# A change to a kernel

A Trainium2 kernel in raw Bass. Each change is traced through the code before it is run; then its result is given, and at the end why.

## The inputs

From the reference program:

~~~python
D_MODEL = 1024
BATCH = 1
SEQ = 256
DEPTH = 2
N_HEADS = 8
HEAD_DIM = 64
QK_WIDTH = 2 * N_HEADS * HEAD_DIM
V_WIDTH = N_HEADS * 2 * HEAD_DIM
Q_BLOCK = 128
ATTN_SCALE = HEAD_DIM ** -0.5
CONV_WIDTH = 31
D_FF = 3584
N_EXPERTS = 8
TOP_K = 2
PLE_DIM = 256
N_EVEN = (DEPTH + 1) // 2
N_ODD = DEPTH // 2
NORM_EPS = 1e-6
LN_EPS = 1e-5
kernel_name = 'hybrid_diffattn_conformer_moe_ple'
~~~

The reference program's inputs, by name, type and shape:

~~~text
x: float32 [1, 256, 1024]
p: float32 [2, 1, 256, 256]
mix_norm_g: float32 [2, 1024]
ffn_norm_g: float32 [2, 1024]
attn_w_qkv: float32 [1, 1024, 3072]
attn_w_o: float32 [1, 1024, 1024]
attn_g_q: float32 [1, 2, 64]
attn_g_k: float32 [1, 2, 64]
attn_lam_q1: float32 [1, 64]
attn_lam_k1: float32 [1, 64]
attn_lam_q2: float32 [1, 64]
attn_lam_k2: float32 [1, 64]
attn_g_sub: float32 [1, 128]
conv_w_pw1: float32 [1, 1024, 2048]
conv_b_pw1: float32 [1, 2048]
conv_w_dw: float32 [1, 31, 1024]
conv_b_dw: float32 [1, 1024]
conv_ln_g: float32 [1, 1024]
conv_ln_b: float32 [1, 1024]
conv_w_pw2: float32 [1, 1024, 1024]
conv_b_pw2: float32 [1, 1024]
ffn_w_gate: float32 [1, 1024, 3584]
ffn_w_up: float32 [1, 1024, 3584]
ffn_w_down: float32 [1, 3584, 1024]
moe_w_router: float32 [1, 1024, 8]
moe_b_router: float32 [1, 8]
moe_w_gate: float32 [1, 8, 1024, 3584]
moe_w_up: float32 [1, 8, 1024, 3584]
moe_w_down: float32 [1, 8, 3584, 1024]
ple_w_proj: float32 [2, 256, 1024]
ple_norm_g: float32 [2, 1024]
ple_gate_norm_g: float32 [2, 1024]
ple_w_gate: float32 [2, 1024, 1024]
~~~

## The kernel

This version passes the check below. Parts that the changes do not touch are left out, as marked.

~~~python
from contextlib import ExitStack
import concourse.bass as bass
from concourse import mybir
F32 = mybir.dt.float32
F32R = mybir.dt.float32r
I32 = mybir.dt.int32
ACT = mybir.ActivationFunctionType
ALU = mybir.AluOpType
AX = mybir.AxisListType.X
P = 128
CW = 512
UNIT = 2 * CW
# ... lines 13 to 15 left out
CG = 32
RING = 14
SPLIT = 4
def program(nc, x, p, mix_norm_g, ffn_norm_g, attn_w_qkv, attn_w_o, attn_g_q, attn_g_k,
# ... lines 20 to 24 left out
    _, S, D = x.shape
    T = S // P
    KT = D // P
# ... lines 28 to 35 left out
    LIGHT = P // 2
    HW = CW // 2
    GW = 2 * CW
    GROUPS = 4
    EXTRA = P // 4
    QW = HW // 2
    NQ = 4
    BIG = P + EXTRA
# ... lines 44 to 65 left out
    with ExitStack() as ctx:
# ... lines 67 to 90 left out
        xel, sgl, hTl, selTl = overlay(
            ("extra_act", [P, KT, EXTRA], F32), ("extra_silu", [P, HW], F32), ("extra_hidden_T", [P, 2, P], F32),
            ("extra_one_hot_T", [P, S], F32))
        pnat1, pTlo1 = overlay(("p_rows_1", [P, T, 2 * P], F32), ("p_T_lo_1", [P, 2, S], F32R))
        sb("late_region", [P, 2 * HW + KT * EXTRA + S])
        hhi, = overlay(("h_rows_hi", [P, T, D], F32R))
# ... lines 97 to 101 left out
        xehi, xelo, hlo = overlay(("job_act_hi", [P, KT, P], F32R), ("job_act_lo", [P, KT, P], F32R),
# ... lines 103 to 106 left out
        sg, hid, hThi, hTlo, ysb, sel, selg, selT = overlay(
# ... lines 108 to 111 left out
        _, hTf, _, selgl, _, hidl, sell = overlay(
# ... lines 113 to 115 left out
            ("extra_hidden", [P, HW], F32), ("extra_one_hot", [P, T, EXTRA], F32R))
# ... lines 117 to 120 left out
        sg_row, hid_row, hThi_row, hTlo_row = row_of(sg), row_of(hid), row_of(hThi), row_of(hTlo)
# ... lines 122 to 139 left out
        ps = ctx.enter_context(nc.psum_tensor("psum", [P, 8, CW], F32))
# ... lines 141 to 253 left out
        yl_done = sem("extra_y_done")
# ... lines 255 to 266 left out
        sc_ready = sem("scatter_ready")
# ... lines 268 to 272 left out
        def row_tile(f, s):
            if s == 3:
                return slice(f * P, (f + 1) * P)
            at = f // 2 * 2 * P
            return slice(at + f % 2, at + 2 * P, 2)
# ... lines 278 to 302 left out
            def step(self, ins):
                self.wait(self.add(ins))
# ... lines 305 to 314 left out
        def _(sp):
# ... lines 316 to 325 left out
            def feed_forward(first, wg, wu, wd, j=None, proj=None):
                def rows(at, s):
# ... lines 328 to 331 left out
                for s in range(STEPS):
                    columns(at, wg, s, j)
                    at += 2
                    if s:
                        rows(at, s - 1)
# ... lines 337 to 342 left out
                rows(at, STEPS - 1)
            def shifted_copies():
                sp.wait_ge(lo_done, U_PW1 + 6)
                sp.wait_ge(glu_done, 1)
                shift(sp, slice(0, 4), range(4), x4_in[0])
                sp.wait_ge(lo_done, U_PW1 + 10)
                sp.wait_ge(glu_done, 2)
                shift(sp, slice(4, 6), range(0, 2), x4_in[1])
                shift(sp, slice(6, 8), range(0, 2), x4_in[2])
                sp.wait_ge(conv4_used, KT)
            def expert(first, wg, wu, wd, j=None):
# ... lines 354 to 359 left out
                def rows(s):
# ... lines 361 to 364 left out
                for s in range(3):
                    wide(GATE[s], wg, s)
                    if s:
                        rows(s - 1)
# ... lines 369 to 371 left out
                rows(2)
                rows(3)
# ... lines 374 to 401 left out
            expert(U_MOE // 2, *weights_of(slice(1, 2)), 1)
# ... lines 403 to 415 left out
        def _(pool):
# ... lines 417 to 443 left out
            pool.dma_start(ysb[:, :], ffn_norm_g[1:2, :].broadcast_to([P, D])).then_inc(g_in, 16)
            pool.wait_ge(sc_ready, 8)
            embedding_inputs(1)
        @block.tensor
        def _(pe):
# ... lines 449 to 454 left out
            def linear_unit(u, i, banks, tiles, j=None, ah=ahi, al=alo):
                wait_unit(u, j)
                s = u % SPLIT
                for k in range(2):
                    kt = 2 * i + k
                    cols = slice(k * CW, (k + 1) * CW)
                    for t in range(tiles):
                        rows = slice(t * P, (t + 1) * P)
                        last = three(ps[:, banks + t, :], ah[:, kt, rows], al[:, kt, rows],
                                     whi[:, s, cols], wlo[:, s, cols], kt == 0, kt == KT - 1)
                last.then_inc(unit_used, 1)
            def transpose_half(src, half, banks=4):
                for b in range(2):
                    bank = banks + 2 * half + b
                    for k in range(2):
                        for t in range(T):
                            kt = 4 * half + 2 * b + k
                            at = k * S + t * P
                            last = pe.transpose(ps[:, bank, at:at + P], src[:, t, kt * P:(kt + 1) * P],
# ... lines 474 to 495 left out
            def down(u, n, s, tiles, j, i, side=lambda place: None):
                pe.wait_ge(hTlo_done, after(n, STEPS, i))
                for i in range(4):
                    half = i // 2
                    wait_unit(u + i, j)
                    for k in range(2):
                        kt = 2 * (i % 2) + k
                        cols = slice(k * CW, (k + 1) * CW)
# ... lines 504 to 565 left out
            def scores(h):
# ... lines 567 to 570 left out
                heads = [slice(c * HD, (c + 1) * HD) for c in range(2)]
                b = 2 * (h % 2)
                for c, rows in enumerate(heads):
                    pe.matmul(ps[:, b + c, 0:P], qT[rows, h, 0:P], kT[rows, h, 0:P],
                              start=True, stop=False, skip_group_check=True)
                for c, rows in enumerate(heads):
                    pe.matmul(ps[:, b + c, P:3 * P], qT[rows, h, P:S], kT[rows, h, 0:S],
                              start=False, stop=False, skip_group_check=True)
                for c in range(2):
                    blocks = ps[:, b + c, :].rearrange("p (k n) -> p k n", n=P)[:, 0:4:2, :]
                    last = pe.matmul(blocks, ident_r[:, :], mask_r[:, :].unsqueeze(1).broadcast_to([P, 2, P]),
                                     start=False, stop=True, skip_group_check=True)
                last.then_inc(s_ready, 1)
            def head_out(h):
# ... lines 585 to 587 left out
                b, e = 6 + h % 2, slice(h * P, (h + 1) * P)
# ... lines 589 to 613 left out
            def p_transpose(i, bank):
                pe.wait_ge(p_in, 32 + 16 * i)
                for k in range(2):
                    for t in range(T):
                        last = pe.transpose(ps[:, bank, k * S + t * P:k * S + (t + 1) * P],
                                            (pnat, pnat1)[i][:, t, k * P:(k + 1) * P], ident[:, :])
                last.then_inc(pT_ready, 1)
            def p_project(u, j, i, banks=0):
                pe.wait_ge(pTlo_done, i + 1)
                for k in range(2):
                    wait_unit(u + k, j)
                    s = (u + k) % SPLIT
                    for t in range(T):
                        if j is None and k == 0 and t == 1:
                            pe.wait_ge(hTlo_done, STEPS)
                        for half in range(2):
                            rows, cols = slice(t * P, (t + 1) * P), slice(half * CW, (half + 1) * CW)
                            last = three(ps[:, banks + 2 * t + half, :], (pThi, pThi1)[i][:, k, rows],
                                         (pTlo, pTlo1)[i][:, k, rows],
# ... lines 633 to 655 left out
            for c in range(4):
                pe.wait_ge(chunk_free, C_PW1 + c - 1)
                for i in range(4):
# ... lines 659 to 662 left out
                    for k in range(2):
                        kt = 2 * i + k
                        for b in range(4):
                            cols = slice(k * CW + b * P, k * CW + (b + 1) * P)
                            bank, at = 2 * (c % 2) + b // 2, (b % 2) * S
                            last = three(ps[:, bank, at:at + S], whi[:, u % SPLIT, cols],
                                         wlo[:, u % SPLIT, cols], ahi[:, kt, :], alo[:, kt, :],
                                         kt == 0 and b % 2 == 0, kt == KT - 1, skip_group_check=True)
                    last.then_inc(unit_used, 1)
                    if c == 0 and i == 1:
                        x_transpose(3, 1)
                if c == 0:
                    pe.wait_ge(rdiag_done, 1)
                    for t in range(T):
                        last = pe.matmul(ps[:, 4, t * P:(t + 1) * P], ones[:, :],
                                         xn[:, 0, S + t * P:S + (t + 1) * P], start=True, stop=True)
                    last.then_inc(rbc_ready, 1)
            for ch in range(KT):
                pe.wait_ge(x4_in[max(ch // 2 - 1, 0)], 16 * 16)
                pe.wait_ge(w4_done, ch + 1)
                if ch >= 4:
                    pe.wait_ge(convp_done, ch - 3)
                for k in range(TAPG):
                    for g in range(4):
                        rows = slice(g * CG, (g + 1) * CG)
                        last = pe.matmul(ps[rows, 4 + ch % 4, 0:S], w4(ch)[:, k, rows],
                                         x4[:, ch, g, 4 * k:4 * k + S], start=k == 0, stop=k == TAPG - 1)
                last.then_inc(conv4_used, 1)
            pe.wait_ge(glu_done, 2)
            for ch in range(KT):
                pe.wait_ge(convp_done, ch + 1)
                last = pe.matmul(ps[:, 0, 0:S], ones[:, :], cy[:, ch, :], start=ch == 0, stop=ch == KT - 1)
            last.then_inc(mean_ready, 1)
            for b in range(KT):
                pe.wait_ge(csq_done, b // 4 + 1)
                last = pe.matmul(ps[:, 3, 0:S], ones[:, :], csq[:, b, :], start=b == 0, stop=b == KT - 1)
            last.then_inc(var_ready, 1)
            linear(U_PW2, C_PW2, NO, 5, update=4)
            x_transpose(4, 1)
            for t in range(T):
                rows = slice(t * P, (t + 1) * P)
                for kt in range(KT):
                    pe.wait_ge(alo_done, 24 + kt // 2 + 1)
                    for a in (ahi, alo):
                        last = pe.matmul(ps[:, 0, 2 * t * NE:2 * (t + 1) * NE], a[:, kt, rows], wr2[:, kt, :],
                                         start=kt == 0 and a is ahi, stop=kt == KT - 1 and a is alo)
            last.then_inc(log_ready, 1)
            pe.wait_ge(rm_done, 1)
            m = small[:, 112:128].rearrange("p (t e) -> p t e", t=T)
            pe.matmul(ps[:, 1, 0:NE], upper[:, :], m[:, 0, :], start=True, stop=True)
            pe.matmul(ps[:, 1, NE:2 * NE], ones[:, :], m[:, 0, :], start=True, stop=False)
            pe.matmul(ps[:, 1, NE:2 * NE], upper[:, :], m[:, 1, :], start=False, stop=True)
# ... lines 715 to 746 stand in the diff
                    return after(GROUPS + n, GROUPS, j)
                def wait_raw(u):
                    slot = (u // 2) % RING
                    pe.wait_ge(piece_in[slot], after(16 * (u // 2 // RING + 1), 16 * (JOB // 2 // RING), j))
                def wide_unit(u, lhs, bank, first, last):
                    wait_raw(u)
                    for half in range(2):
                        ins = pe.matmul(ps[halves[half], bank, :], lhs, raw(u)[:, half * CW:(half + 1) * CW],
                                        start=first, stop=last)
                    ins.then_inc(lo_done, 1)
                def narrow_unit(u, i, bank):
                    wait_raw(u)
                    for k in range(2):
                        for half in range(2):
                            at = k * CW + half * HW
                            ins = pe.matmul(ps[halves[half], bank, 0:HW], xe[:, 2 * i + k, :], raw(u)[:, at:at + HW],
                                            start=i + k == 0, stop=i == 3 and k == 1)
                    ins.then_inc(lo_done, 1)
                def light_linear(unit, s, bank, middle=None):
                    for i in range(UNITS[s]):
                        if s < 3:
                            wide_unit(first + unit + i, xe[:, i, :], bank, i == 0, i == KT - 1)
                        else:
                            narrow_unit(first + unit + i, i, bank)
                        if i == 1 and middle is not None:
                            light_transpose(middle)
                def light_transpose(s):
                    pe.wait_ge(gh_done, step(s + 1))
                    for f in range(UNITS[s] // 2):
                        last = pe.transpose(ps[:, 2, f * P:(f + 1) * P], hid_row[:, row_tile(f, s)], ident[:, :])
                    last.then_inc(ghT_ready, 1)
                def light_down(s):
                    pe.wait_ge(ghThi_done, step(s + 1))
                    per = UNITS[s] // 2
                    for kt in range(UNITS[s]):
                        wide_unit(first + DOWN[s] + kt, hTf[:, kt % per, halves[kt // per]], 3,
                                  s == 0 and kt == 0, s == 3 and kt == UNITS[3] - 1)
                if last_job:
                    p_transpose(1, 7)
                    pe.wait_ge(sc_done, 4 * j + 4)
                    p_project(U_PROJ1, j, 1, 4)
                else:
                    pe.sem_inc(unit_used, JOB)
                pe.wait_ge(xe_done, j + 2)
                for s in range(GROUPS):
                    pe.wait_ge(gsilu_done, step(s))
                    if s == 2 and last_job:
                        pe.wait_ge(selT_done, j + 1)
                    light_linear(GATE[s], s, 0, s - 1 if s else None)
                    if s == 0:
                        pe.wait_ge(sc_done, 4 * j + 4)
                    if s in (1, 2):
                        light_down(s - 1)
                    if s == 1:
                        select_transpose(j, 2 if last_job else 6)
                    light_linear(UP[s], s, 1)
# ... lines 803 to 809 stand in the diff
                    t, half = (n % 2, n // 2) if last_job else (n // 2, n % 2)
                    pe.matmul(ps[:, n if last_job else (4, 5, 3, 2)[n], :], selT[halves[half], t * P:(t + 1) * P],
                              ysb[halves[half], 0:CW], start=True, stop=True).then_inc(sc_ready, 1)
            def small_job(j):
                def step(n):
                    return after(GROUPS + n, GROUPS, j)
                def wide_unit(u, hi, lo, banks, first, last):
                    wait_unit(u, j)
                    for half in range(2):
                        cols = slice(half * CW, (half + 1) * CW)
                        ins = three(ps[:, banks + half, :], hi, lo, whi[:, u % SPLIT, cols], wlo[:, u % SPLIT, cols],
                                    first, last)
                    ins.then_inc(unit_used, 1)
                def small_linear(unit, s, banks, middle=None):
                    for i in range(UNITS[s]):
                        if s < 3:
                            wide_unit(U_MOE + unit + i, xehi[:, i, :], xelo[:, i, :], banks, i == 0, i == KT - 1)
                        else:
                            linear_unit(U_MOE + unit + i, i, banks, 1, j, xehi, xelo)
                        if middle is not None and i == (3 if s < 3 else 0):
                            small_transpose(middle)
                def small_transpose(s):
                    pe.wait_ge(gh_done, step(s + 1))
                    for f in range(UNITS[s]):
                        last = pe.transpose(ps[:, 2 + f // 4, f % 4 * P:(f % 4 + 1) * P],
                                            hid_row[:, row_tile(f, s)], ident[:, :])
                    last.then_inc(ghT_ready, 1)
                def small_down(s):
                    pe.wait_ge(ghTlo_done, step(s + 1))
                    for kt in range(UNITS[s]):
                        rows = slice(kt * P, (kt + 1) * P)
                        wide_unit(U_MOE + DOWN[s] + kt, hThi_row[:, rows], hTlo_row[:, rows], 4,
                                  s == 0 and kt == 0, s == 3 and kt == UNITS[3] - 1)
                pe.wait_ge(xelo_done, j + 1)
                for s in range(GROUPS):
                    pe.wait_ge(gsilu_done, step(s))
                    small_linear(GATE[s], s, 0, s - 1 if s else None)
                    if s == 0:
                        pe.wait_ge(sc_done, 4 * j + 4)
                    if s in (1, 2):
                        small_down(s - 1)
                    if s == 1:
                        select_transpose(j)
                    if s == 3:
                        pe.wait_ge(ghTlo_done, step(3))
# ... lines 855 to 861 stand in the diff
                    for t in range(T):
                        pe.matmul(ps[:, 2 + 2 * half + t, :], selT[:, t * P:(t + 1) * P],
                                  ysb[:, half * CW:(half + 1) * CW], start=True, stop=True).then_inc(sc_ready, 1)
            def big_job(j):
                base = U_MOE + JOB * j
                quarters = [slice(q * EXTRA, (q + 1) * EXTRA) for q in range(NQ)]
                seen = GROUPS * j
                def wide_unit(unit, hi, lo, banks, first, last):
                    pe.wait_ge(big_lo_done, unit + 1)
                    s = (U_MOE + unit) % SPLIT
                    for half in range(2):
                        cols = slice(half * CW, (half + 1) * CW)
                        ins = three(ps[:, banks + half, :], hi, lo, whi[:, s, cols], wlo[:, s, cols], first, last)
                    ins.then_inc(unit_used, 1)
                def narrow_unit(unit, i, bank):
                    pe.wait_ge(big_lo_done, unit + 1)
                    s = (U_MOE + unit) % SPLIT
                    for k in range(2):
                        kt, cols = 2 * i + k, slice(k * CW, (k + 1) * CW)
                        ins = three(ps[:, bank, :], xehi[:, kt, :], xelo[:, kt, :], whi[:, s, cols], wlo[:, s, cols],
                                    kt == 0, kt == KT - 1)
                    ins.then_inc(unit_used, 1)
                def extra_linear(unit, s, i, at):
                    w = raw(U_MOE + unit)
                    if s < 3:
                        for q in range(NQ):
                            ins = pe.matmul(ps[quarters[q], 6, at:at + HW], xel[:, i, :], w[:, q * HW:(q + 1) * HW],
                                            start=i == 0, stop=i == KT - 1)
                    else:
                        for k in range(2):
                            for q in range(NQ):
                                cols = slice(k * CW + q * QW, k * CW + (q + 1) * QW)
                                ins = pe.matmul(ps[quarters[q], 6, at:at + QW], xel[:, 2 * i + k, :], w[:, cols],
                                                start=i + k == 0, stop=i == 3 and k == 1)
                    ins.then_inc(lo_done, 1)
                def extra_down(unit, s, kt):
                    w = raw(U_MOE + unit)
                    per = UNITS[s] // NQ
                    for q in range(NQ):
                        ins = pe.matmul(ps[quarters[q], 7, 0:HW], hTl[:, kt % per, quarters[kt // per]],
                                        w[:, q * HW:(q + 1) * HW],
                                        start=s == 0 and kt == 0, stop=s == 3 and kt == UNITS[3] - 1)
                    ins.then_inc(lo_done, 1)
                def section(s, main, extra, behind):
                    for i in range(UNITS[s]):
                        main(i)
# ... lines 908 to 917 left out
                def hidden_T(s):
                    pe.wait_ge(gh_done, GROUPS + seen + s + 1)
                    for f in range(UNITS[s]):
                        last = pe.transpose(ps[:, 2 + f // 4, f % 4 * P:(f % 4 + 1) * P],
                                            hid_row[:, row_tile(f, s)], ident[:, :])
                    last.then_inc(ghT_ready, 1)
                def extra_hidden_T(s):
                    pe.wait_ge(lh_done, s + 1)
                    for f in range(UNITS[s] // NQ):
                        last = pe.transpose(ps[:, 3, f * P:(f + 1) * P], hidl[:, row_tile(f, s)], ident[:, :])
                    last.then_inc(lhT_ready, 1)
                def down_section(s):
# ... lines 930 to 932 left out
                    def main(kt):
                        rows = slice(kt * P, (kt + 1) * P)
                        wide_unit(DOWN[s] + kt, hThi_row[:, rows], hTlo_row[:, rows], 4,
# ... lines 936 to 939 left out
                    section(s, main, lambda kt: extra_down(DOWN[s] + kt, s, kt), behind)
                def in_gate(s):
                    def behind(i):
                        if s == 0 and i == 0:
                            for kt in range(KT):
                                cols, at = slice(kt * P, (kt + 1) * P), slice(kt * EXTRA, (kt + 1) * EXTRA)
                                for t in range(T):
                                    pe.matmul(ps[:, 7, at], hhi[:, t, cols], sell[:, t, :], start=t == 0, stop=False)
                                    ins = pe.matmul(ps[:, 7, at], hlo[:, t, cols], sell[:, t, :],
                                                    start=False, stop=t == T - 1)
                            ins.then_inc(xel_ready, 1)
                        if s == 0 and i == UNITS[s] - 1:
                            pe.wait_ge(xel_done, 1)
                        if s == 0 and i == 3:
                            pe.wait_ge(sc_done, 4 * j + 4)
                            pe.wait_ge(selg_done, j + 1)
                            pe.wait_ge(selgl_done, 1)
                            for t in range(T):
                                ins = pe.transpose(ps[:, 2, t * P:(t + 1) * P], selg[:, t, :], ident[:, :])
                            ins.then_inc(selT_ready, 1)
                            for t in range(T):
                                ins = pe.transpose(ps[:, 3, t * P:(t + 1) * P], selgl[:, t, :], ident[:, :])
                            ins.then_inc(selTl_ready, 1)
                        if s and i == (3 if s < 3 else 0):
                            hidden_T(s - 1)
                        if s and i == UNITS[s] - 1:
                            pe.wait_ge(lh_done, s)
                    return behind
                def in_up(s):
                    def behind(i):
                        if i == UNITS[s] - 1:
                            pe.wait_ge(lsilu_done, s + 1)
                    return behind
                pe.wait_ge(xelo_done, j + 1)
                for s in range(GROUPS):
                    pe.wait_ge(gsilu_done, GROUPS + seen + s)
                    linear_section(GATE[s], s, 0, 0, in_gate(s))
                    if s == 0:
                        pe.wait_ge(selT_done, j + 1)
                        pe.wait_ge(selTl_done, 1)
                    if s in (1, 2):
                        down_section(s - 1)
                    if s == 3:
                        pe.wait_ge(ghTlo_done, GROUPS + seen + 3)
                    linear_section(UP[s], s, 2, HW, in_up(s))
# ... lines 985 to 991 stand in the diff
                    if not half:
# ... lines 993 to 1001 stand in the diff
            pairs, last = job_counts(pe)
            with pe.Fori(0, pairs) as i:
# ... lines 1004 to 1011 stand in the diff
        @block.scalar
        def _(act):
            def split_hi(u, j):
                act.wait_ge(piece_in[(u // 2) % RING],
                            after(16 * (u // 2 // RING + 1), 16 * (JOB // 2 // RING), j))
                if u >= SPLIT:
                    act.wait_ge(unit_used, after(u - SPLIT + 1, JOB, j))
                act.activation(whi[:, u % SPLIT, :], raw(u), ACT.Copy).then_inc(hi_done, 1)
            split = Splitter(split_hi)
            own = Order(act, act_seq)
            rows = [(V_MIX, mix_norm_g, 16), (V_FFN, ffn_norm_g, 16), (V_PLEG, ple_gate_norm_g, 16),
                    (V_BPW1, conv_b_pw1, 16), (V_BDW, conv_b_dw, 8), (V_LNG, conv_ln_g, 8),
                    (V_LNB, conv_ln_b, 8)]
            for at, src, n in rows:
                act.dma_start(kT[at:at + n, 0, 0:P], src.rearrange("l (c n) -> (l c) n", n=P)
                              ).then_inc(consts_in, 16)
            for at, src in ((V_GQ, attn_g_q), (V_GK, attn_g_k)):
                act.dma_start(kT[at:at + 1, 0, 0:P], src.rearrange("l c n -> l (c n)")).then_inc(consts_in, 16)
            act.dma_start(kT[V_GSUB:V_GSUB + 1, 0, 0:P], attn_g_sub).then_inc(consts_in, 16)
            def square_half(r, half):
                act.wait_ge(x_half, 2 * (r - 1) + half + 1)
                cols = slice(half * CW, (half + 1) * CW)
                act.activation(xn[:, 0, cols], xres[:, 0, cols], ACT.Square,
                               accum_out=ssq[:, 2 * half:2 * half + 1]).then_inc(ssq_a, 1)
            def root(r):
                act.wait_ge(sum_done, r)
                act.activation(std, ssum, ACT.Sqrt, bias=eps, scale=1.0 / D).then_inc(std_done, 1)
            def hi_half(tp, half, gain, banks=4):
                for b in range(2):
                    act.wait_ge(tp_ready, tp + 2 * half + b + 1)
                    for k in range(2):
                        kt = 4 * half + 2 * b + k
                        ins = act.activation(ahi[:, kt, :], ps[:, banks + 2 * half + b, k * S:(k + 1) * S],
                                             ACT.Copy, scale=gain(kt))
                    ins.then_inc(ahi_done, 1)
            def vec(at):
                return lambda kt: vecs[:, at + kt:at + kt + 1]
            act.wait_ge(x_in, 16 * T)
            act.activation(xn[:, 0, :], xres[:, 0, :], ACT.Square, accum_out=ssum[:, 0:1]).then_inc(first_a, 1)
            act.wait_ge(first_a, 1)
            act.wait_ge(first_d, 1)
            act.activation(std, ssum, ACT.Sqrt, bias=eps, scale=1.0 / D).then_inc(first_std, 1)
            act.wait_ge(vecs_done, 1)
            for half in range(2):
                hi_half(0, half, vec(V_MIX))
# ... lines 1057 to 1087 left out
            def exps(h):
# ... lines 1089 to 1091 left out
                for t in range(T):
                    for c in range(2):
                        i = 4 * (h % 3) + 2 * t + c
                        keys = slice(0, P) if t == 0 else slice(P, 3 * P)
# ... lines 1096 to 1222 left out
            shift(act, slice(4, 6), range(2, 4), x4_in[1])
            for ch in range(4):
                conv_out(ch)
            shift(act, slice(6, 8), range(2, 4), x4_in[2])
# ... lines 1227 to 1250 left out
            for t in range(T):
                act.wait_ge(hf_done, t + 1)
                act.activation(hhi[:, t, :], hrow[:, t, :], ACT.Copy).then_inc(hhi_done, 1)
# ... lines 1254 to 1261 left out
            def gather_light(n, j, banks=(6, 7), last_alone=False):
                for b in range(2):
                    act.wait_ge(xe_ready, after(n + b + 1, 2, j))
                    ins = act.activation(xe[:, 4 * b:4 * b + 4, :],
                                         ps[:, banks[b], :].rearrange("p (k n) -> p k n", k=4)[:, :, 0:LIGHT],
# ... lines 1267 to 1272 left out
            def light_job(j, then_small=True, last_job=False):
                first = U_MOE + (2 if last_job else 0)
                def step(n):
                    return after(GROUPS + n, GROUPS, j)
                def hidden_T(s):
                    act.wait_ge(ghT_ready, step(s + 1))
                    n = UNITS[s] // 2
                    act.activation(hTf[:, 0:n, :], ps[:, 2, 0:n * P].rearrange("p (f n) -> p f n", f=n),
                                   ACT.Copy).then_inc(ghThi_done, 1)
                act.sem_inc(hi_done, JOB)
                for s in range(GROUPS):
                    if s:
                        hidden_T(s - 1)
                    cols = UNITS[s] * HW // 4
                    act.wait_ge(lo_done, after(first + GATE[s] + UNITS[s], JOB, j))
                    act.wait_ge(gh_done, step(s))
                    act.activation(sg_row[:, 0:cols], ps[:, 0, 0:cols], ACT.Silu).then_inc(gsilu_done, 1)
                    if s == 1:
                        act.wait_ge(selT_ready, j + 1)
                        act.activation(selT[:, :], ps[:, 2 if last_job else 6, 0:S], ACT.Copy).then_inc(selT_done, 1)
                hidden_T(3)
                if then_small:
                    gather_hi(2, j)
                    split.j, split.next = j + 1, U_MOE
                    split.to(U_MOE + 2)
                elif not last_job:
                    gather_light(2, j, last_alone=True)
                act.wait_ge(lo_done, after(first + JOB, JOB, j))
                act.activation(ysb[:, 0:CW], ps[:, 3, :], ACT.Copy).then_inc(y_done, 2)
                if then_small:
                    split.to(U_MOE + 4)
            def small_job(j):
                def step(n):
                    return after(GROUPS + n, GROUPS, j)
# ... lines 1307 to 1311 left out
                for s in range(GROUPS):
# ... lines 1313 to 1320 left out
                    if s == 1:
                        split.to(U_MOE + UP[1] + 3)
                        act.wait_ge(selT_ready, j + 1)
                        act.activation(selT[:, :], ps[:, 6, 0:S], ACT.Copy).then_inc(selT_done, 1)
# ... lines 1325 to 1328 left out
                for half in range(2):
                    act.activation(ysb[:, half * CW:(half + 1) * CW], ps[:, 4 + half, :],
                                   ACT.Copy).then_inc(y_done, 1)
            def big_job(j):
# ... lines 1333 to 1339 left out
                def extra_T(s):
                    act.wait_ge(lhT_ready, s + 1)
                    n = UNITS[s] // NQ
                    act.activation(hTl[:, 0:n, :], ps[:, 3, 0:n * P].rearrange("p (f n) -> p f n", f=n),
                                   ACT.Copy).then_inc(lhT_done, 1)
                for s in range(GROUPS):
                    u, n = U_MOE + GATE[s], UNITS[s]
                    if s == 0:
                        split.to(u + 6)
                        act.wait_ge(xel_ready, 1)
                        act.activation(xel[:, :, :], ps[:, 7, 0:KT * EXTRA].rearrange("p (k n) -> p k n", k=KT),
# ... lines 1351 to 1353 left out
                        act.activation(selT[:, :], ps[:, 2, 0:S], ACT.Copy).then_inc(selT_done, 1)
                        act.activation(selTl[:, :], ps[:, 3, 0:S], ACT.Copy).then_inc(selTl_done, 1)
# ... lines 1356 to 1377 left out
                for half in range(2):
                    act.activation(ysb[:, half * CW:(half + 1) * CW], ps[:, 4 + half, :],
                                   ACT.Copy).then_inc(y_done, 1)
            light_job(0)
# ... lines 1382 to 1384 left out
            with act.Fori(0, pairs) as i:
                light_job(2 * i + 2)
                small_job(2 * i + 3)
            with act.Fori(2 * pairs + 2, last) as j:
                light_job(j, then_small=False)
# ... lines 1390 to 1395 left out
            light_job(last, then_small=False, last_job=True)
# ... lines 1397 to 1409 left out
        def _(dve):
# ... lines 1411 to 1416 left out
            def square_half(r, half):
                cols = slice(half * CW, (half + 1) * CW)
# ... lines 1419 to 1512 left out
            for h in range(H):
# ... lines 1514 to 1521 left out
                parts = (slice(0, P), slice(P, 3 * P))
# ... lines 1523 to 1607 left out
            def gated_add(i, c, r):
                cols = slice(c * CW, (c + 1) * CW)
# ... lines 1610 to 1728 left out
            for t in range(T):
                dve.scalar_tensor_tensor(hrow[:, t, :], xres[:, t, :], rstd[:, t:t + 1], ysb[:, :],
# ... lines 1731 to 1733 left out
            tmp = selT[:, :].rearrange("p (i n) -> p i n", n=16)
# ... lines 1735 to 1759 left out
            for t in range(T):
                dve.wait_ge(hhi_done, t + 1)
                dve.tensor_tensor(hlo[:, t, :], hrow[:, t, :], hhi[:, t, :].bitcast(F32),
# ... lines 1763 to 1778 left out
            def one_hot(col):
                for t in range(T):
                    ins = dve.tensor_scalar(sel[:, t, :], iota[:, :], jpos[:, t, col], None, ALU.is_equal)
                ins.then_inc(sel_done, 1)
            def one_hot_gated(col, slots):
                for t in range(T):
                    lanes = iota[:, 0:slots].unsqueeze(1).broadcast_to([P, P // slots, slots])
                    ins = dve.tensor_scalar(selg[:, t, :].rearrange("p (o n) -> p o n", n=slots), lanes,
                                            jpos[:, t, col], jgate[:, t, col], ALU.is_equal, ALU.mult)
                ins.then_inc(selg_done, 1)
            one_hot(slice(0, 1))
            one_hot_gated(slice(0, 1), LIGHT)
# ... lines 1791 to 1804 left out
            dve.tensor_scalar(first64, iota_e, 0.0, float(LIGHT), ALU.is_equal, ALU.mult)
# ... lines 1806 to 1811 left out
            own.step(dve.tensor_scalar(cap, top8, float(EXTRA), float(P), ALU.mult, ALU.add))
# ... lines 1813 to 1819 left out
            own.step(dve.tensor_scalar(heavy, size, LIGHT + 0.5, None, ALU.is_gt))
# ... lines 1821 to 1838 left out
            for t in range(T):
                for part in range(2):
                    cols = slice(part * NE, (part + 1) * NE)
# ... lines 1842 to 1881 left out
            def scatter_add(j, banks):
                for k in range(4):
                    half, t = (k % 2, k // 2) if banks[0] == 4 else (k // 2, k % 2)
                    dve.wait_ge(sc_ready, 4 * j + k + 1)
                    cols = xres[:, t, half * CW:(half + 1) * CW]
                    dve.tensor_tensor(cols, cols, ps[:, banks[k], :], ALU.add).then_inc(sc_done, 1)
            def light_job(j, following, then_small=True, last_job=False):
                first = U_MOE + (2 if last_job else 0)
                def step(n):
                    return after(GROUPS + n, GROUPS, j)
                dve.sem_inc(ghTlo_done, GROUPS)
                for s in range(GROUPS):
                    cols = UNITS[s] * HW // 4
                    dve.wait_ge(gsilu_done, step(s + 1))
                    dve.wait_ge(lo_done, after(first + UP[s] + UNITS[s], JOB, j))
                    dve.wait_ge(ghT_ready, step(s))
                    dve.tensor_tensor(hid_row[:, 0:cols], sg_row[:, 0:cols], ps[:, 1, 0:cols],
                                      ALU.mult).then_inc(gh_done, 1)
                    if s == 2:
                        following()
                if then_small:
                    gather_lo(j)
                dve.wait_ge(lo_done, after(first + JOB, JOB, j))
            def small_job(j):
                def step(n):
                    return after(GROUPS + n, GROUPS, j)
# ... lines 1908 to 1931 left out
                small_lo(3)
                scatter_add(j, (2, 3, 4, 5))
            def split_big(u, j):
                dve.wait_ge(hi_done, U_MOE + JOB * j + u + 1)
                dve.tensor_tensor(wlo[:, (U_MOE + u) % SPLIT, :], raw(U_MOE + u),
                                  whi[:, (U_MOE + u) % SPLIT, :].bitcast(F32), ALU.subtract).then_inc(big_lo_done, 1)
            def big_job(j):
                base = U_MOE + JOB * j
                seen = GROUPS * j
                units = Splitter(split_big)
                units.j = j
                def hidden(s):
                    n = UNITS[s] // 4
                    dve.wait_ge(unit_used, base + UP[s] + UNITS[s])
                    dve.wait_ge(gsilu_done, GROUPS + seen + s + 1)
                    dve.wait_ge(ghT_ready, GROUPS + seen + s)
                    dve.tensor_tensor(hid[:, 0:n, :], sg[:, 0:n, :], ps[:, 2:2 + n, :], ALU.mult).then_inc(gh_done, 1)
                    cols = UNITS[s] // 4 * QW
                    dve.wait_ge(lo_done, base + UP[s] + UNITS[s])
                    dve.wait_ge(lsilu_done, s + 1)
                    if s:
                        dve.wait_ge(lhT_ready, s)
                    dve.tensor_tensor(hidl[:, 0:cols], sgl[:, 0:cols], ps[:, 6, HW:HW + cols],
                                      ALU.mult).then_inc(lh_done, 1)
                def hidden_lo(s):
                    n = UNITS[s] // 4
                    dve.wait_ge(ghThi_done, GROUPS + seen + s + 1)
                    dve.tensor_tensor(hTlo[:, 0:n, :], ps[:, 2:2 + n, :], hThi[:, 0:n, :].bitcast(F32),
                                      ALU.subtract).then_inc(ghTlo_done, 1)
                units.to(4)
                scatter_add(0, (4, 5, 3, 2))
                one_hot_gated(slice(1, 2), P)
                for t in range(T):
                    lanes = iota[:, 0:EXTRA].unsqueeze(1).broadcast_to([P, NQ, EXTRA])
                    ins = dve.tensor_scalar(selgl[:, t, :].rearrange("p (o n) -> p o n", n=EXTRA), lanes,
                                            extra_pos[:, t:t + 1], jgate[:, t, 1:2], ALU.is_equal, ALU.mult)
                ins.then_inc(selgl_done, 1)
                for s in range(1, GROUPS):
                    units.to(GATE[s] + 3)
                    hidden(s - 1)
                    units.to(GATE[s] + (7 if s < 3 else 4))
                    hidden_lo(s - 1)
                    if s == 2:
                        next_one_hot(j, slice(2, 3))
                units.to(UP[3] + UNITS[3] + 3)
                hidden(3)
# ... lines 1978 to 1989 stand in the diff
                own.step(dve.tensor_scalar(extra_pos, jpos[:, :, 1], -float(P), None, ALU.add))
                for t in range(T):
                    n = own.add(dve.tensor_scalar(sell[:, t, :], iota[:, 0:EXTRA], extra_pos[:, t:t + 1], None,
                                                  ALU.is_equal))
                own.wait(n)
            light_job(0, first_following)
            big_job(1)
            pairs, last = job_counts(dve)
            with dve.Fori(0, pairs) as i:
                j = 2 * i + 2
                one_hot_gated(bass.ds(j, 1), LIGHT)
                light_job(j, lambda: next_one_hot(j, bass.ds(j + 1, 1)))
                split.j, split.next = 2 * i + 3, U_MOE
                split.to(U_MOE + 2)
                scatter_add(j, (4, 5, 3, 2))
                split.to(U_MOE + 4)
                small_job(2 * i + 3)
            with dve.Fori(2 * pairs + 2, last) as j:
                one_hot_gated(bass.ds(j, 1), LIGHT)
                light_job(j, lambda: next_one_hot(j, bass.ds(j + 1, 1)), then_small=False)
                scatter_add(j, (4, 5, 3, 2))
            dve.wait_ge(pThi_done, 2)
            dve.tensor_tensor(pTlo1[:, :, :], ps[:, 7, :].rearrange("p (k n) -> p k n", k=2),
                              pThi1[:, :, :].bitcast(F32), ALU.subtract).then_inc(pTlo_done, 1)
            split.j, split.next = last, U_PROJ1
            split.to(U_PROJ1 + 2)
            one_hot_gated(bass.ds(last, 1), LIGHT)
            light_job(last, lambda: None, then_small=False, last_job=True)
            for half in range(2):
                dve.wait_ge(sc_ready, 4 * last + (2 * half + 2))
                cols = xres[:, :, half * CW:(half + 1) * CW]
                dve.tensor_tensor(cols, cols, ps[:, 2 * half:2 * half + 2, :], ALU.add).then_inc(x_half, 1)
            split.next = U_GATE1
            for half in range(2):
                split.to(U_GATE1 + half + 1)
                lo_half(7, half, vec(V_PLEG + KT), 0)
            split.to(U_GATE1 + 4)
            dve.wait_ge(x_half, 10)
            for half in range(2):
                square_half(5, half)
            root(5)
            embed_norm(1, 4)
            for c in range(NO):
                split.to(U_END)
                gated_add(1, c, 6)
INPUTS = ["x", "p", "mix_norm_g", "ffn_norm_g", "attn_w_qkv", "attn_w_o", "attn_g_q", "attn_g_k",
# ... lines 2036 to 2054 left out
~~~

## The check

Each version is built for the chip and then run in the instruction-level simulator with its race detector on. The run must end, and the outputs must be finite and agree with the reference within bounds. A version can fail by a data race, a semaphore race, a deadlock, NaN or inf, wrong values, a read of memory that it has not written, or a refusal by the build. The simulator fills memory that was never written with NaN and refuses most reads of bytes that still belong to an earlier tile. The race detector takes semaphore waits and drains, with what follows from them, as order. Queue order serves between TensorE's matmuls and transposes, except in the row-tile case below; on another engine it does not order a compute instruction's write after an earlier compute instruction's read, whatever the distance. It also counts as data races, when nothing orders them, two engines on one PSUM bank and 32-partition quadrant, reads included; two matmuls from different row tiles of one tiling mode into one bank and quadrant; and two Pool instructions in which different Q7 cores both read or both write the same 16 partitions, the cores being counted from each operand's start partition. A wait on an engine's compute instruction covers its earlier compute instructions. Most reads of SBUF or PSUM bytes last written under another tensor's name are refused, padding included.

## Change 1, to the kernel above

~~~diff
--- before.py
+++ after.py
@@ -715,32 +715,33 @@
             pe.matmul(ps[:, 1, 2 * NE:3 * NE], ones[:, :], m[:, 0, :], start=True, stop=False)
             pe.matmul(ps[:, 1, 2 * NE:3 * NE], ones[:, :], m[:, 1, :], start=False,
                       stop=True).then_inc(cnt_ready, 1)
-            def gather(half, bank):
+            def gather(half, bank, slots):
                 for k in range(4):
                     kt = 4 * half + k
                     cols = slice(kt * P, (kt + 1) * P)
+                    at = slice(k * P, k * P + slots)
                     for t in range(T):
-                        pe.matmul(ps[:, bank, k * P:(k + 1) * P], hhi[:, t, cols], sel[:, t, :],
+                        pe.matmul(ps[:, bank, at], hhi[:, t, cols], sel[:, t, 0:slots],
                                   start=t == 0, stop=False)
-                        last = pe.matmul(ps[:, bank, k * P:(k + 1) * P], hlo[:, t, cols], sel[:, t, :],
+                        last = pe.matmul(ps[:, bank, at], hlo[:, t, cols], sel[:, t, 0:slots],
                                          start=False, stop=t == T - 1)
                 last.then_inc(xe_ready, 1)
             pe.wait_ge(hlo_done, T)
             pe.wait_ge(sel_done, 1)
-            gather(0, 6)
-            gather(1, 7)
+            gather(0, 6, LIGHT)
+            gather(1, 7, LIGHT)
             pe.sem_inc(ghT_ready, GROUPS)
             def select_transpose(j, bank=6):
                 pe.wait_ge(selg_done, j + 1)
                 for t in range(T):
                     last = pe.transpose(ps[:, bank, t * P:(t + 1) * P], selg[:, t, :], ident[:, :])
                 last.then_inc(selT_ready, 1)
-            def next_gather(j, second=7):
+            def next_gather(j, slots, second=7):
                 pe.wait_ge(selT_done, j + 1)
                 pe.wait_ge(sel_done, j + 2)
-                gather(0, 6)
-                gather(1, second)
-            def light_job(j, last_job=False):
+                gather(0, 6, slots)
+                gather(1, second, slots)
+            def light_job(j, then_small=True, last_job=False):
                 first = U_MOE + (2 if last_job else 0)
                 halves = [slice(half * LIGHT, (half + 1) * LIGHT) for half in range(2)]
                 def step(n):
@@ -803,7 +804,7 @@
                 light_down(2)
                 light_transpose(3)
                 if not last_job:
-                    next_gather(j)
+                    next_gather(j, P if then_small else LIGHT)
                 light_down(3)
                 pe.wait_ge(y_done, 2 * j + 2)
                 for n in range(4):
@@ -855,7 +856,7 @@
                     small_linear(UP[s], s, 2)
                 small_down(2)
                 small_transpose(3)
-                next_gather(j)
+                next_gather(j, LIGHT)
                 small_down(3)
                 for half in range(2):
                     pe.wait_ge(y_done, 2 * j + (half + 1))
@@ -985,7 +986,7 @@
                 down_section(2)
                 hidden_T(3)
                 extra_hidden_T(3)
-                next_gather(j, 1)
+                next_gather(j, LIGHT, 1)
                 down_section(3)
                 for half in range(2):
                     pe.wait_ge(y_done, 2 * j + (half + 1))
@@ -993,9 +994,13 @@
                         pe.wait_ge(yl_done, 1)
                     for t in range(T):
                         rows, cols = slice(t * P, (t + 1) * P), slice(half * CW, (half + 1) * CW)
-                        pe.matmul(ps[:, 2 + 2 * half + t, :], selT[:, rows], ysb[:, cols], start=True, stop=False)
-                        pe.matmul(ps[:, 2 + 2 * half + t, :], selTl[:, rows], hid_row[:, cols],
-                                  start=False, stop=True).then_inc(sc_ready, 1)
+                        pe.matmul(ps[:, 2 + 2 * half + t, :], selT[:, rows], ysb[:, cols], start=True, stop=False,
+                                  skip_group_check=True)
+                        for k in range(2):
+                            q = quarters[2 * half + k]
+                            ins = pe.matmul(ps[:, 2 + 2 * half + t, k * HW:(k + 1) * HW], selTl[q, rows],
+                                            hid_row[q, 0:HW], start=False, stop=True, skip_group_check=True)
+                        ins.then_inc(sc_ready, 1)
             light_job(0)
             big_job(1)
             pe.wait_ge(tab_done, 1)
@@ -1004,8 +1009,8 @@
                 light_job(2 * i + 2)
                 small_job(2 * i + 3)
             with pe.Fori(2 * pairs + 2, last) as j:
-                light_job(j)
-            light_job(last, last_job=True)
+                light_job(j, then_small=False)
+            light_job(last, then_small=False, last_job=True)
             for half in range(2):
                 x_transpose(5, half, 0)
             gate(U_GATE1, 7, last, lambda c: None, 0)
@@ -1978,12 +1983,8 @@
                 units.to(JOB)
                 hidden_lo(3)
                 dve.wait_ge(lhT_ready, 4)
-                own.step(dve.memset(hid_row[:, :], 0.0))
                 dve.wait_ge(lo_done, base + JOB)
-                for q in range(NQ):
-                    rows = slice(q * EXTRA, (q + 1) * EXTRA)
-                    ins = dve.tensor_copy(hid_row[rows, q * HW:(q + 1) * HW], ps[rows, 7, 0:HW])
-                ins.then_inc(yl_done, 1)
+                dve.tensor_copy(hid_row[:, 0:HW], ps[:, 7, 0:HW]).then_inc(yl_done, 1)
                 scatter_add(j, (2, 3, 4, 5))
             def first_following():
                 next_one_hot(0, slice(1, 2))
~~~

### Trace

1. The hunks in diff order.
 - `gather(half, bank, slots)`: matmul outputs narrow to `at = slice(k * P, k * P + slots)` in banks 6/7 (or 6/1), and the moving operand to `sel[:, t, 0:slots]`. `xe_ready` is unchanged.
 - The first gather becomes `gather(0, 6, LIGHT)` and `gather(1, 7, LIGHT)`, for job 0.
 - `next_gather(j, slots, second=7)` and the PE `light_job(j, then_small=True, last_job=False)` change signature.
 - The light job calls `next_gather(j, P if then_small else LIGHT)`; the small job calls `next_gather(j, LIGHT)`; the big job calls `next_gather(j, LIGHT, 1)`.
 - Big job scatter: the single K=128 matmul on `selTl`/`hid_row` becomes two matmuls on 32-partition slices, into column halves of bank `2 + 2 * half + t`. `skip_group_check=True` is added, and `sc_ready` moves to the second.
 - The PE calls at the end pass `then_small=False`.
 - DVE big job: the `hid_row` memset and its `own.step` go. Four quarter copies become one copy of `ps[:, 7, 0:HW]` into `hid_row[:, 0:HW]`, still incrementing `yl_done`.

2. Gather widths: does any consumer read columns that are no longer written? LIGHT = 64. Job 0 is light, and `gather_light` reads `[:, :, 0:LIGHT]` of each 128-column block, which is exactly columns k*128 to k*128+63. Job 1 (big) is gathered by `light_job(0)` with the default `then_small=True`, so 128 slots. Job 2, after the big job, is light in every case: it is the first of a pair, or in the single loop, or the last job. In the pair loop, `light_job(2 * i + 2)` gathers 128 for the small job 2i+3, and that small job gathers 64 for the light job 2i+4. In the single loop `then_small=False` gives 64, and the successor is light. The last job skips the gather. The ACT calls carry matching flags: `light_job(j, then_small=False)` and `light_job(last, then_small=False, last_job=True)`. Widths and readers agree.

3. Accumulation inside the narrowed gather. For k=0 the t=0 `hhi` product has start=True on columns 0:64, then `hlo` and the two t=1 products add on the same columns. Only after that does k=1 clear the bank's bits, when group 0 is complete. The clear touches bits and leaves data, as the Trainium skill's PSUM page says. Group k=3 (columns 384:448) ends with `xe_ready`. All operands still span 128 partitions, so one row tile is used and TensorE order serves. No fault here.

4. Argument binding: `next_gather(j, LIGHT, 1)` gives second=1, as before. `light_job(last, then_small=False, last_job=True)` is by keyword. These close.

5. DVE side: is `hid_row` free when it is overwritten? PE reads of it in `hidden_T(3)` end with `ghT_ready`. ACT turns that into `ghThi_done`, and `hidden_lo(3)` waits on it with `dve.wait_ge(ghThi_done, GROUPS + seen + s + 1)` before the copy. The extra transposes read `hidl`, and `dve.wait_ge(lhT_ready, 4)` precedes too. The copy's source, bank 7, is complete after `dve.wait_ge(lo_done, base + JOB)`, since `extra_down` increments `lo_done` on its last matmul. The next gather uses banks 6 and 1, so bank 7 has no PE writer then.

6. The removed memset zeroed columns outside each quarter's block. Is any of that still read? The new reads are `hid_row[q, 0:HW]`, with q one 32-row quarter and 256 columns. The copy writes all 128 partitions, columns 0:256, so every byte read is fresh. The removed `own.step` pairs an add with a wait on the same counter, and later `own` waits count from `add`; the helper is left out in part but the pair leaves together. `yl_done` still rises once, and PE waits for 1 before half 0. This closes.

7. Values of the new scatter. `selgl` repeats the same 32 lanes four times (`broadcast_to([P, NQ, EXTRA])`), so each quarter of `selTl` holds the same one-hot. `extra_down` places output columns q*256:(q+1)*256 in partitions of quarter q. For half=0: k=0 uses quarter 0 into bank columns 0:256, k=1 uses quarter 1 into 256:512. For half=1: quarters 2 and 3 give model columns 512:768 and 768:1024. The first matmul (start=True, all 512 columns) sets the bits, and the later two have start=False, so they add. Arithmetic is right. The copied quarter has 32 rows on both operands, so contraction K=32 matches.

8. Legality of the slices: quarter starts are 0, 32, 64 and 96, all allowed tile starts by the Trainium skill's tensor engine page (TensorE: Matmul & The Clock Gate). Output is 128 partitions starting at 0, 256 fp32 columns, within one bank.

9. Which row tiles do the new matmuls run on? The row position comes from where `lhsT`/`rhs` start in SBUF. Trip half=0, t=0:
 - matmul A: `selT[:, rows]` and `ysb[:, cols]`, 128 rows, bank 2, columns 0:512.
 - matmul B (k=0): `selTl[0:32, 0:128]` and `hid_row[0:32, 0:256]`, row tile 0, bank 2, columns 0:256, all four quadrants.
 - matmul C (k=1): `selTl[32:64, 0:128]` and `hid_row[32:64, 0:256]`, row tile 32, bank 2, columns 256:512, all four quadrants.
 B and C have the same tiling mode (32 rows by 128 columns) and different row tiles. Their columns are disjoint, but they share the bank and every quadrant.

10. Does anything order B before C? The loop body between them is only `q = quarters[2 * half + k]`: no wait, and no semaphore on B, since `ins.then_inc(sc_ready, 1)` is attached only after C. Queue order does not serve across row tiles of one tiling mode that write one bank and quadrant. The Trainium skill's PSUM page records that two TensorE writes from different row tiles of one mode into one bank and quadrant collide, and that software must keep them apart. The check names this pair as a data race.

11. The other trips repeat it. Half=0, t=1: bank 3, row tiles 0 and 32. Half=1, t=0: bank 4, tiles 64 and 96. Half=1, t=1: bank 5, tiles 64 and 96. By contrast, the light job's scatter puts half 0 and half 1 of each t in separate banks (`ps[:, n if last_job else (4, 5, 3, 2)[n], :]`), so its 64-row tiles never share one. The old big scatter used only 128-row operands.

12. Do later waits hang? `sc_ready` is still incremented once per (half, t), four in all. `scatter_add(j, (2, 3, 4, 5))` waits for 4j+k+1, and `sc_done` follows. Counts hold, so no deadlock precedes the finding.

13. Weighing. Gather narrowing, the flags, the values and the DVE copy all hold. The fault is the unordered pair of row-tile matmuls in the big job's scatter, present on every schedule because nothing stands between them. It is met in job 1, which always runs. The forecast is a data race of the PSUM bank kind.

Verdict before the run: it fails with a data race (chance of passing: 4 in 100).

### Result

The version failed with a data race.

~~~text
PsumBankConflict: PSUM bank conflict (core 0): PE WRITE(psum) and the earlier PE WRITE(psum) both use PSUM bank 2, partitions 0-31, and nothing orders them: the earlier instruction is PE instruction #3835 and engine PE is only synchronized with PE instructions through #3833. PSUM collision: two Tensor Engine matmuls from different row tiles (stationary operands at SBUF partitions 0 and 32, tiling mode 32x128) write the same PSUM bank quadrant (partitions 0-127 and 0-127) without ordering. The PE array runs different row tiles of one tiling mode concurrently; on trn2 this is NRT error 1004 (PSUM_COLLISION) at 4 or more fp32 columns per matmul and silently wrong sums at 1-2 columns.
Prior Instruction I-5568 :  PE Matmult out=[dt.float32@psum_set+1024:[[4096, 128], [1, 256]]] in=[dt.float32@hidden_set:[[1024, 32], [1, 256]], dt.float32@extra_one_hot_T_set:[[256, 32], [1, 128]]] start_tensor_calc=False stop_tensor_calc=True tile_size=(32, 128) tile_position=(0, 0) 
Current Instruction I-5569 :  PE Matmult out=[dt.float32@psum_set+1280:[[4096, 128], [1, 256]]] in=[dt.float32@hidden_set+32768:[[1024, 32], [1, 256]], dt.float32@extra_one_hot_T_set+8192:[[256, 32], [1, 128]]] start_tensor_calc=False stop_tensor_calc=True tile_size=(32, 128) tile_position=(32, 0)  update:S[scatter_ready]++1
~~~

## Trying a fix

Steps 9 to 11 found this fault. The earlier write I-5568 (`hidden_set`, tile position (0, 0)) is k=0; the current I-5569 (`hidden_set+32768`, position (32, 0)) is k=1, both in bank 2. A repair must make PE wait for k=0's completion before k=1, in every bank.

~~~diff
--- before.py
+++ after.py
@@ -997,9 +997,16 @@
                         pe.matmul(ps[:, 2 + 2 * half + t, :], selT[:, rows], ysb[:, cols], start=True, stop=False,
                                   skip_group_check=True)
-                        for k in range(2):
-                            q = quarters[2 * half + k]
+                    for k in range(2):
+                        q = quarters[2 * half + k]
+                        if k:
+                            pe.wait_ge(yl_done, half + 2)
+                        for t in range(T):
+                            rows = slice(t * P, (t + 1) * P)
                             ins = pe.matmul(ps[:, 2 + 2 * half + t, k * HW:(k + 1) * HW], selTl[q, rows],
                                             hid_row[q, 0:HW], start=False, stop=True, skip_group_check=True)
-                        ins.then_inc(sc_ready, 1)
+                            if k:
+                                ins.then_inc(sc_ready, 1)
+                        if not k:
+                            ins.then_inc(yl_done, 1)
             light_job(0)
             big_job(1)
~~~

Each half issues both 128-row products, then both k=0 products. The last of these raises `yl_done`, from 1 to 2 and then to 3, and PE waits for that count before k=1, which covers both banks. Each increment follows the wait that did not count it, and `sc_ready` still rises four times in its old order. The risks are a left-out use of `yl_done` and a later fault so far hidden; the printed counts and banks speak for a pass. Chance of passing: 87 in 100.

The patched version passed the check.

The run confirms the wait on `yl_done` in the simulator; the patched version was not run on a chip. The sentence that a repair must make PE wait was too strong: the rule would also be met by row tiles that write separate banks, or by the old 128-row product with its zeroed `hid_row`. The patch cures the fault and keeps the narrowed gathers and the single `hid_row` copy. It gives up the overlap of the two row tiles in one bank, which is the fault itself. One wait per half covers both banks, so two waits serve four pairs. That no left-out line uses `yl_done` was assumed.

## Why change 1 failed

The rule that decides the case is in the check and in the message: two matmuls from different row tiles of one tiling mode must not write one bank and quadrant unordered, and disjoint columns do not help. Before the change, `selTl[:, rows]` with `hid_row[:, cols]` spanned 128 rows, so one row tile did the work and queue order served.

A chip would be harmed: each matmul has 256 columns, and the message gives error 1004 on trn2 at 4 or more fp32 columns. This kernel was not run on one.

The trace in hindsight. The forecast before the first run was right, and steps 9 and 10 decided it. Recounted, step 11's banks hold: `2 + 2 * half + t` gives 2, 3, 4, 5, with tiles 0 and 32 for the first two and 64 and 96 for the others. The message shows only the bank 2 pair; the failing run did not go past it. Step 5 rested on left-out scalar lines for the link from `ghT_ready` to `ghThi_done`, and step 2 on the unprinted rest of the small job's gather. The patched version passed with the narrowed gathers and with the single `hid_row` copy of steps 5 and 6, which settles both doubts for the simulator.

To carry over. When a full-height matmul is split by contraction rows into several accumulating matmuls, check the start partition of each stationary operand: different row tiles of one mode may not write one PSUM bank and quadrant unordered, even in disjoint columns.
